# A change to a kernel

A Trainium2 kernel in raw Bass. Each change is traced through the code before it is run; then its result is given, and at the end why.

## The inputs

From the reference program:

~~~python
D_MODEL = 1024
BATCH = 1
SEQ = 1024
DEPTH = 1
CHUNK = 64
RET_HEADS = 8
RET_DQK = 64
RET_DV = 128
SB_HEADS = 8
SB_DH = 64
SB_BLOCK = 128
D_FF = 4 * D_MODEL
ROPE_BASE = 10000.0
EPS = 1e-6
RET_QK = RET_HEADS * RET_DQK
RET_V = RET_HEADS * RET_DV
SB_W = SB_HEADS * SB_DH
IN_SPLITS = (RET_QK, RET_QK, RET_V, RET_V, SB_W, SB_W, SB_W, D_MODEL, D_MODEL)
D_IN = 2 * RET_QK + 2 * RET_V + 3 * SB_W + 2 * D_MODEL
kernel_name = "hybrid_retention_stickbreaking_block"
_drawn_inputs = setup_inputs
def setup_inputs(seed: int = 0) -> dict:
    key = jax.random.key(seed)
    ks = jax.random.split(key, 18)
    nrm = jax.random.normal
    f32 = jnp.float32
    x = nrm(ks[0], (BATCH, SEQ, D_MODEL), f32)
    c = nrm(ks[1], (BATCH, D_MODEL), f32)
    offset = jax.random.randint(ks[2], (BATCH, 1), 0, 256, dtype=jnp.int32) * CHUNK
    positions = (offset + jnp.arange(SEQ, dtype=jnp.int32)[None, :]).astype(jnp.int32)
    ada_w = nrm(ks[3], (DEPTH, D_MODEL, 6 * D_MODEL), f32) * D_MODEL ** -0.5
    ada_b = 0.01 * nrm(ks[4], (DEPTH, 6 * D_MODEL), f32)
    pre_mix_g = 1.0 + 0.02 * nrm(ks[5], (DEPTH, D_MODEL), f32)
    post_mix_g = 1.0 + 0.02 * nrm(ks[6], (DEPTH, D_MODEL), f32)
    pre_ffn_g = 1.0 + 0.02 * nrm(ks[7], (DEPTH, D_MODEL), f32)
    post_ffn_g = 1.0 + 0.02 * nrm(ks[8], (DEPTH, D_MODEL), f32)
    w_in = nrm(ks[9], (DEPTH, D_MODEL, D_IN), f32) * D_MODEL ** -0.5
    ret_gn_g = 1.0 + 0.02 * nrm(ks[10], (DEPTH, RET_V), f32)
    w_ret_branch = nrm(ks[11], (DEPTH, RET_V, D_MODEL), f32) * RET_V ** -0.5
    w_sb_branch = nrm(ks[12], (DEPTH, SB_W, D_MODEL), f32) * SB_W ** -0.5
    w_out = nrm(ks[13], (DEPTH, D_MODEL, D_MODEL), f32) * D_MODEL ** -0.5
    w_ff1 = nrm(ks[14], (DEPTH, D_MODEL, D_FF), f32) * D_MODEL ** -0.5
    w_ff2 = nrm(ks[15], (DEPTH, D_FF, D_MODEL), f32) * D_FF ** -0.5
    return {"x": x, "c": c, "positions": positions, "ada_w": ada_w, "ada_b": ada_b,
            "pre_mix_g": pre_mix_g, "post_mix_g": post_mix_g, "pre_ffn_g": pre_ffn_g,
            "post_ffn_g": post_ffn_g, "w_in": w_in, "ret_gn_g": ret_gn_g,
            "w_ret_branch": w_ret_branch, "w_sb_branch": w_sb_branch, "w_out": w_out,
            "w_ff1": w_ff1, "w_ff2": w_ff2}
def setup_inputs(seed=0):
    import zlib
    import numpy as np
    out = dict(_drawn_inputs(seed))
    spreads = {}
    factors = {'ada_b': 3.199,
     'pre_mix_g': 3.441,
     'post_mix_g': 4.805,
     'pre_ffn_g': 53.121,
     'post_ffn_g': 81.11,
     'ret_gn_g': 60.729}
    for name, (base, spread) in spreads.items():
        noise = np.random.default_rng([zlib.crc32(name.encode()), seed]).standard_normal(out[name].shape)
        drawn = base * np.exp(spread * noise) if base else spread * noise
        out[name] = __import__('jax').numpy.asarray(drawn.astype(out[name].dtype))
    for name, factor in factors.items():
        out[name] = (out[name] * factor).astype(out[name].dtype)
    return out
~~~

## The kernel

This version passes the check below. Parts that the changes do not touch are left out, as marked.

~~~python
import math
from contextlib import ExitStack
import numpy as np
import concourse.bass as bass
from concourse import mybir
P = 128
D = 1024
S = 1024
T = S // P
KC = D // P
HALF = 512
CHUNK = 64
# ... lines 13 to 16 left out
PIECE = 2048
RAW = PIECE // 2
STICK_G, STICK_TILES = 2, 16
# ... lines 20 to 25 left out
PC_STICK = 0
PC_GATE = PC_STICK + 3 * STICK_G
PC_RET = PC_GATE + 3 * GATE_G
# ... lines 29 to 32 left out
TL_STICK = 1
TL_GATE = TL_STICK + STICK_G * STICK_TILES
# ... lines 35 to 47 left out
ADA_V = 8
# ... lines 49 to 71 left out
STICK_BESIDE = {
    0: ((2, 0, 8), (3, 0, 8)), 1: ((4, 0, 8), (5, 0, 8)), 2: ((6, 0, 8),), 3: ((7, 0, 8), (8, 0, 8)), 4: ((9, 0, 8),),
    5: ((10, 0, 4),), 6: ((10, 4, 8),), 7: ((11, 0, 8),), 8: ((12, 0, 4),), 9: ((12, 4, 8),), 10: ((13, 0, 8),),
    12: ((14, 0, 5),), 13: ((14, 5, 8), (15, 0, 3)), 14: ((15, 3, 8),), 15: ((16, 0, 4),), 16: ((16, 4, 8),), 17: ((17, 0, 4),),
    18: ((17, 4, 8),), 19: ((18, 0, 8),), 20: ((19, 0, 8),), 21: ((20, 0, 8),), 22: ((21, 0, 8),),
    24: ((22, 0, 5),), 25: ((22, 5, 8), (23, 0, 3)), 26: ((23, 3, 8),), 27: ((24, 0, 8),), 28: ((25, 0, 8),), 29: ((26, 0, 4),),
    30: ((26, 4, 8),), 31: ((27, 0, 8),), 32: ((28, 0, 4),), 33: ((28, 4, 8),), 34: ((29, 0, 8),),
# ... lines 79 to 85 stand in the diff
P1, P4, P6, P5, P7, P3, P2 = range(7)
P_FSLOT = (0, 1, 2, 0, 1, 2, 0)
P_WSLOT = (0, 1, 2, 3, 0, 1, 2)
H_ORDER = ((0, 0), (0, 1), (1, 0), (1, 1), (2, 0), (2, 1), (3, 1), (3, 0))
H_TOKENS = tuple((c, th) for th in range(2) for c in range(4))
# ... lines 91 to 95 left out
class Steps:
    def __init__(self, eng, sem):
        self.eng, self.sem, self.n, self.add = eng, sem, 0, None
    def __call__(self, instruction):
        self.n += 1
        instruction.then_inc(self.sem, 1)
        self.eng.wait_ge(self.sem, self.n if self.add is None else self.add + self.n)
    def enter(self, it, per):
        self.add, self.first, self.per = it * per, self.n, per
    def leave(self, turns):
        assert self.n - self.first == self.per, (self.n - self.first, self.per)
        self.n, self.add = self.first + turns * self.per, None
def build_block(nc, x, wstream, ada, ada_rows, smalls, pos, ident, maskd, dprime, adab, postg, out, m1_dram, mods, x2_dram):
# ... lines 109 to 112 left out
    with ctx:
        def sem(name):
            return ctx.enter_context(nc.semaphore(name))
        def sb(name, shape, dt, c=ctx):
            return c.enter_context(nc.sbuf_tensor(name, shape, dt))
        w_hi = sb("w_hi", [P, 2, PIECE], f32r)
        w_lo = sb("w_lo", [P, 2, PIECE], f32r)
        raw = sb("raw", [P, 2, RAW], f32)
        id_f = sb("id_f", [P, P], f32)
        sm = sb("sm", [P, C_END], f32)
        scale2 = sb("scale2", [P, KC], f32)
        shift2 = sb("shift2", [P, KC], f32)
        silu_c = sb("silu_c", [P, KC], f32)
        tiny = sb("tiny", [P, 96], f32)
        ones = sb("ones", [P, 1], f32)
# ... lines 128 to 133 left out
        with ExitStack() as c:
            ada_s = sb("ada_s", [P, 2 * ADA_V, D], f32, c)
        with ExitStack() as c:
            hid = sb("hid", [P, 4, S], f32, c)
            w2 = sb("w2", [P, 4, RAW], f32, c)
# ... lines 139 to 146 left out
        with ExitStack() as c:
# ... lines 148 to 152 left out
            pos_i = sb("pos_i", [P, T], i32, c)
            pos_f = sb("pos_f", [P, T], f32, c)
            msk_f = sb("msk_f", [P, P], f32, c)
# ... lines 156 to 158 left out
        with ExitStack() as c:
# ... lines 160 to 166 left out
            sg = sb("sg", [P, 2, 2, HALF], f32, c)
            uu = sb("uu", [P, 2, 2, HALF + 8], f32, c)
            id_b = sb("id_b", [P, P], bf16, c)
            msk_b = sb("msk_b", [P, P], bf16, c)
            ada_r = sb("ada_r", [P, ADA_RING, RAW], f32, c)
# ... lines 172 to 198 left out
        w_hi4, w_lo4 = (w[:, :, :].rearrange("p a (b n) -> p (a b) n", b=2) for w in (w_hi, w_lo))
# ... lines 200 to 209 left out
        ps = ctx.enter_context(nc.psum_tensor("ps", [P, 8, HALF], f32))
        pg = ps[:, 0:4, :]
        px = ps[:, 4:8, :]
        o_banks = ps[:, 3:5, 0:RET_DV]
        s_banks = ps[:, 5:7, 0:P]
        kv_bank = ps[:, 7, 0:2 * RET_DV]
        def chunk_bank(u):
            return ps[:, 2 + u % 6 if u < 8 else 4 + (u - 8) % 3, :]
        def x_slot(i):
            return xs[:, (i + 4) % T, :]
        def ada_bank(v, hv):
            return px[0:1, (0, 2, 0, 0)[v] + hv, :]
        def qk_bank(t):
            return ps[:, (6, 7, 0, 1, 2, 3, 6, 7)[t], 0:256]
        def tile_bank(n):
# ... lines 225 to 231 stand in the diff
        gemm_done = sem("gemm_done")
        ev_act, ev_dve = sem("ev_act"), sem("ev_dve")
        ada_sum, n1_sc = sem("ada_sum"), sem("n1_sc")
        ada_acc, ada_row_in = sem("ada_acc"), [sem(f"ada_row_in{n}") for n in range(ADA_RING)]
        ada_mm, ada_ev, mods_out = sem("ada_mm"), sem("ada_ev"), sem("mods_out")
        act_own, dve_own = sem("act_own"), sem("dve_own")
        ang_ready, trig_done = sem("ang_ready"), sem("trig_done")
        n1_root, n1_x, n1_tr, n1_split = sem("n1_root"), sem("n1_x"), sem("n1_tr"), sem("n1_split")
        ada_in = [sem(f"ada_in{n}") for n in range(ADA_V + 1)]
        qk_low, ada_half = sem("qk_low"), sem("ada_half")
        z_done, sg_done, scan_done, a_done = sem("z_done"), sem("sg_done"), sem("scan_done"), sem("a_done")
        at_tr, at_ready, av_done = sem("at_tr"), sem("at_ready"), sem("av_done")
        sbt_ready, sbt_split, pad_set = sem("sbt_ready"), sem("sbt_split"), sem("pad_set")
        m1_out, m1_in, cols_in, cols_ready = sem("m1_out"), sem("m1_in"), sem("cols_in"), sem("cols_ready")
        dp_in, rot_done, qk_tr, qkT_ready = [sem("dp_in0"), sem("dp_in1")], sem("rot_done"), sem("qk_tr"), sem("qkT_ready")
        kdec_done, s_done, st_ready, kv_done = sem("kdec_done"), sem("s_done"), sem("st_ready"), sem("kv_done")
        state_done, o_done, o_copied = sem("state_done"), sem("o_done"), sem("o_copied")
        rvar_ready, rroot_done, rnorm_done = sem("rvar_ready"), sem("rroot_done"), sem("rnorm_done")
        sig_done, r_tr, r_gated, r_hi_done, r_lo_done = (
            sem("sig_done"), sem("r_tr"), sem("r_gated"), sem("r_hi_done"), sem("r_lo_done"))
        gl_mm, mix_hi, mix_lo = sem("gl_mm"), sem("mix_hi"), sem("mix_lo")
        rows_in, gtg_ready, x_in = sem("rows_in"), sem("gtg_ready"), [sem("x_in_lo"), sem("x_in_hi"), sem("x_in_last")]
        y_root, x2_root, x2_ready, x2_out, n2_x, n2_tr, n2_sc, n2_split = (
            sem("y_root"), sem("x2_root"), sem("x2_ready"), sem("x2_out"), sem("n2_x"), sem("n2_tr"), sem("n2_sc"), sem("n2_split"))
        ff_sq, ff_hi, ff_lo, ff_s = sem("ff_sq"), sem("ff_hi"), sem("ff_lo"), sem("ff_s")
        w2_in, ff_whi, ff_wlo, ff_t, ff_ev = [sem(f"w2_in{b}") for b in range(4)], sem("ff_whi"), sem("ff_wlo"), sem("ff_t"), sem("ff_ev")
        fin_root, fin_x2 = sem("fin_root"), sem("fin_x2")
        fin_ready, out_done, rows2_in = sem("fin_ready"), sem("out_done"), sem("rows2_in")
        gtg2_ready = sem("gtg2_ready")
        block = ctx.enter_context(nc.Block())
        @block.sync
        def _(sp):
            def load(src, slot, after):
                if after is not None:
                    sp.wait_ge(*after)
                sp.dma_start(raw[:, slot, :], src).then_inc(raw_full[slot], 16)
            xv = x.rearrange("(t p) d -> p t d", p=P)
            def x_load(n, lo, hi):
# ... lines 270 to 275 stand in the diff
            x_load(1, 2, 4)
            for n in range(ADA_V - 1):
                ada_load(n, 2 * n, 2 * n + 2)
            for n in range(ADA_V - 1, ADA_V + 1):
                ada_load(n, n + 7, n + 8)
            def piece_in(n):
                for h in range(2):
                    load(wstream[2 * n + h, :, :], h, (w_split, 4 * n + 2 * h - 2))
            def ada_rows_in(lo, hi):
                for m in range(lo, hi):
                    if m >= ADA_RING:
                        sp.wait_ge(ada_acc, m - ADA_RING + 1)
                    sp.dma_start(ada_r[:, m % ADA_RING, :], ada_rows[m, :, :]).then_inc(ada_row_in[m % ADA_RING], 16)
# ... lines 289 to 291 left out
            for n in range(2, PC_GATE + 3):
                piece_in(n)
            ada_rows_in(0, 6)
            piece_in(PC_GATE + 3)
            ada_rows_in(6, 12)
            piece_in(PC_GATE + 4)
            ada_rows_in(12, 19)
            piece_in(PC_GATE + 5)
            ada_rows_in(19, 26)
            piece_in(PC_GATE + 6)
            ada_rows_in(26, 32)
            with sp.Fori(PC_GATE + 7, PC_FF) as n:
# ... lines 304 to 308 left out
            def ff_second(g, b, after):
                sp.wait_ge(*after)
                sp.dma_start(w2[:, b, :], unit(g, 4 + b)).then_inc(w2_in[b], 16)
# ... lines 312 to 315 left out
            sp.wait_ge(gemm_done, TL_FF)
            sp.dma_start(xb[:, 3, :], x.rearrange("(t p) d -> p t d", p=P)[:, 7, :]).then_inc(x_in[2], 16)
            for b in range(4):
                ff_second(0, b, (gemm_done, TL_FF))
            with sp.Fori(1, FF_G) as g:
# ... lines 321 to 328 left out
            for t in range(T):
                sp.wait_ge(fin_ready, t + 1)
                sp.dma_start(ov[:, t, :], y[:, t, :]).then_inc(out_done, 16)
            sp.wait_ge(out_done, 16 * T)
        @block.gpsimd
        def _(pool):
            def piece(n, use, slot, free):
                if free is not None:
                    pool.wait_ge(gemm_done, free)
                for h in range(2):
                    part = slice(h * RAW, (h + 1) * RAW)
                    pool.wait_ge(raw_full[h], 16 * use)
                    nc.gpsimd.tensor_tensor(w_hi[:, slot, part], raw[:, h, :], zero[:, 0:1].broadcast_to([P, RAW]), ALU.add).then_inc(w_split, 1)
                    pool.wait_ge(w_split, 4 * n + 2 * h + 1)
                    nc.gpsimd.tensor_tensor(w_lo[:, slot, part], raw[:, h, :], w_hi[:, slot, part].bitcast(f32),
# ... lines 344 to 355 stand in the diff
                piece(PC_GATE + j, RAW_GATE // 2 + j + 1, j % 2, TL_GATE + free)
            with pool.Fori(0, RET_G // 2) as g:
                for j, slot, free in ((0, 0, -4), (1, 1, 0), (2, 0, 8), (3, 1, 16), (4, 0, 20), (5, 1, 28)):
                    piece(PC_RET + 6 * g + j, RAW_RET // 2 + 6 * g + j + 1, slot,
                          TL_RET + 2 * RET_TILES * g + free)
            with pool.Fori(0, MERGE_G) as g:
                for j, slot, free in ((0, 0, -4), (1, 1, 0)):
                    piece(PC_MERGE + 2 * g + j, RAW_MERGE // 2 + 2 * g + j + 1, slot,
                          TL_MERGE + MERGE_TILES * g + free)
            for j in range(5):
                piece(PC_OUT + j, RAW_OUT // 2 + j + 1, j % 2, TL_OUT + OUT_TILES * (j - 1))
            for j in range(5, OUT_G):
                for h in range(2):
                    part = slice(h * RAW, (h + 1) * RAW)
                    pool.wait_ge(out_whi, 2 * (j - 5) + h + 1)
                    nc.gpsimd.tensor_tensor(w_lo[:, j % 2, part], raw[:, h, :], w_hi[:, j % 2, part].bitcast(f32),
# ... lines 372 to 377 left out
            def ff_group(g):
# ... lines 379 to 400 left out
                for c in range(2):
                    low(g, FF_UNITS + c, c, raw[:, c, :])
                pool.wait_ge(ff_wlo, FF_UNITS * g + FF_UNITS + 2)
            for c in range(4):
                low(0, c, c, raw[:, c % 2, :])
            ff_group(0)
            with pool.Fori(1, FF_G - 1) as g:
                for c in range(2, 4):
                    low(g, c, c, raw[:, c - 2, :])
                ff_group(g)
            for c in range(2, 4):
                low(FF_G - 1, c, c, raw[:, c - 2, :])
# ... lines 413 to 417 left out
        def _(pe):
            def tile(outp, lhs, rhs, chunks, sem=gemm_done, ready=None):
# ... lines 420 to 426 left out
                last.then_inc(sem, 1)
            def piece_T(n, slot, xh, xl, free, banks=pg, chunks=KC, cols=256, order=TT, after=None):
                pe.wait_ge(w_split, 4 * n + 4)
                for j, (m, th) in enumerate(order):
                    if free(j) is not None:
                        pe.wait_ge(*free(j))
                    tile(banks[:, j % 4, :],
                         lambda k: tuple(w[:, slot, k * cols + m * P:k * cols + (m + 1) * P] for w in (w_hi, w_lo)),
# ... lines 435 to 438 left out
            def piece_N(n, slot, xh, xl, free, chunks=KC, cols=256, after=None, tiles=range(T), bank=lambda t: pg[:, t % 4, 0:256], ready=None):
                pe.wait_ge(w_split, 4 * n + 4)
                for t in tiles:
                    if free(t) is not None:
                        pe.wait_ge(*free(t))
                    tile(bank(t),
                         lambda k: (xh[:, k, t * P:(t + 1) * P], xl[:, k, t * P:(t + 1) * P]),
                         lambda k: tuple(w[:, slot, k * cols:(k + 1) * cols] for w in (w_hi, w_lo)),
                         chunks, ready=ready if t == tiles[0] else None)
# ... lines 448 to 454 stand in the diff
                if u in (0, 8):
                    pe.wait_ge(n1_x, 4 * (th + 1))
                if u in (6, 7):
                    pe.wait_ge(n1_split, 2 * (u - 5))
                if u >= 11:
                    pe.wait_ge(n1_split, 2 * (u - 2))
                for q in range(4):
                    last = nc.tensor.transpose(chunk_bank(u)[:, q * P:(q + 1) * P],
                                               x_slot(4 * th + q)[:, c * P:(c + 1) * P], id_f[:, :])
                last.then_inc(n1_tr, 1)
            def ada_columns(v, rows_, vector, start, stop):
                for c in range(KC):
                    last = nc.tensor.matmul(ps[:, 0, v * KC + c:v * KC + c + 1], rows_[:, c * P:(c + 1) * P], vector,
                                            start=(start and c == 0), stop=stop, skip_group_check=True)
                return last
            def ada_slice(n):
                v, k = divmod(n, ADA_V)
# ... lines 472 to 491 stand in the diff
                return nc.tensor.matmul(outp, lo, r_hi_, start=False, stop=stop)
            def scores(U):
                G, k = divmod(U, N_UNITS)
                i, b0, b1, diagonal = UNITS[k]
                w = (b1 - b0) * P
# ... lines 497 to 508 left out
                if diagonal:
                    for h in range(2):
                        nc.tensor.matmul(z_bank(2 * U + h, w)[:, w - P:w], id_b[:, :], msk_b[:, :], start=False, stop=True).then_inc(z_done, 1)
            def weights_transposed(U):
# ... lines 513 to 516 left out
                for h in range(2):
                    for b in range(b1 - b0):
                        last = nc.tensor.transpose(px[:, h, b * P:(b + 1) * P], sg[:, U % 2, h, b * P:(b + 1) * P], id_f[:, :])
# ... lines 520 to 538 left out
            def stick_tile(n, k0=0, k1=KC):
                kind, at, tok = STICK_TILE[n]
                piece = 3 * (at // 2) + 2 * (at % 2) if kind in "qk" else 3 * at + 1 if kind == "v" else PC_GATE
                slot = piece % 2
                if k0 == 0:
                    pe.wait_ge(w_split, 4 * piece + 4)
                    if n >= 4:
                        pe.wait_ge(*((ev_act, EA_STICK + n - 1) if STICK_TILE[n - 2][0] in "va" else (qk_low, LOW_AFTER[n - 1])))
                for k in range(k0, k1):
                    if kind == "v":
                        l, r_ = ((a[:, k, tok * P:(tok + 1) * P] for a in (a_hi, a_lo)), (w[:, slot, k * 256:(k + 1) * 256] for w in (w_hi, w_lo)))
                    else:
                        m, th = ("qk".index(kind), tok) if kind in "qk" else TT[tok]
                        l, r_ = ((w[:, slot, k * 256 + m * P:k * 256 + (m + 1) * P] for w in (w_hi, w_lo)),
# ... lines 553 to 556 left out
            def gate_tile(j):
                m, th = TT[j]
                pe.wait_ge(w_split, 4 * (PC_GATE + 1) + 4)
# ... lines 560 to 563 left out
                tile(pg[:, j, :], lambda k: tuple(w[:, 1, k * 256 + m * P:k * 256 + (m + 1) * P] for w in (w_hi, w_lo)),
# ... lines 565 to 588 left out
            def ada_row(v):
# ... lines 590 to 592 left out
                for hv in range(2):
                    last = nc.tensor.matmul(ada_bank(v, hv), ones[:, 0:1], acc[:, v, hv, :], start=True, stop=True)
                last.then_inc(ada_mm, 1)
            for g in range(GATE_G):
                ea, ev = EA_GATE + 8 * g, EV_GATE + 8 * g
                n = PC_GATE + 3 * g
# ... lines 599 to 610 left out
            def ret_group(g, sub, it):
                ea, ev = EA_RET + 8 * g, EV_RET + 12 * g
                n = PC_RET + 3 * g
                def qk_transposed(i):
# ... lines 615 to 617 left out
                    for m in range(2):
                        last = nc.tensor.transpose(px[:, i % 2, m * P:(m + 1) * P], qk[:, i, m * P:(m + 1) * P], id_f[:, :])
# ... lines 620 to 634 left out
                def g_steps(lo, hi):
                    for step in range(lo, hi):
                        (m, th), k = TT[step // KC], step % KC
                        out_ = pg[:, step // KC, :]
                        (wh, wl), (xh, xl) = ((a[:, sub, k * 256 + m * P:k * 256 + (m + 1) * P] for a in (w_hi, w_lo)),
# ... lines 640 to 673 left out
            def r_transposed(g, u):
# ... lines 675 to 678 left out
                for q in range(4):
                    last = nc.tensor.transpose(px[:, u % 2, q * P:(q + 1) * P],
                                               qk[:, 4 * th + q, h * P:(h + 1) * P], id_f[:, :])
# ... lines 682 to 693 left out
            def h2_transposed(u):
# ... lines 695 to 698 left out
                for q in range(4):
                    src = xb[:, q, c * P:(c + 1) * P] if th else x_lo[:, 2 * q + c // 4, (c % 4) * P:(c % 4 + 1) * P]
                    last = nc.tensor.transpose(px[:, u % 4, q * P:(q + 1) * P], src, id_f[:, :])
# ... lines 702 to 755 left out
            def ff_last(g):
                ev = FF_EVS * g
                ff_hidden(g, H_TOKENS)
                for n in range(16):
                    t, d = divmod(n, 2)
                    bank = ps[:, (n + 4) % 8, :]
# ... lines 762 to 783 left out
                    last.then_inc(gemm_done, 1)
            ff_group(0)
            with pe.Fori(1, FF_G - 1) as g:
                ff_group(g)
            ff_last(FF_G - 1)
# ... lines 789 to 801 stand in the diff
                own(nc.scalar.activation(sq[:, :], x_slot(i), ACT.Square, scale=D ** -0.5, accum_out=tiny[:, i:i + 1]))
            def root_x(th):
                nc.scalar.activation(tiny[:, 16 + 4 * th:20 + 4 * th], tiny[:, 4 * th:4 * th + 4], ACT.Sqrt,
                                     bias=tiny[:, 91:92]).then_inc(n1_root, 1)
            def scale_x(u):
                c = u % KC
                act.wait_ge(n1_tr, u + 1)
                nc.scalar.activation(chunk_bank(u), chunk_bank(u), ACT.Identity, bias=shift1[:, c:c + 1],
                                     scale=scale1[:, c:c + 1]).then_inc(n1_sc, 1)
# ... lines 811 to 819 stand in the diff
                if 2 <= u < 6:
                    square_x(u + 2)
            root_x(1)
            def high(n):
                kind, at, tok = STICK_TILE[n]
                bank = tile_bank(n)
                act.wait_ge(gemm_done, TL_STICK + n + 1)
                if kind == "v":
                    nc.scalar.activation(vs[:, at, tok, :, :].rearrange("p a d -> p (a d)"), bank[:, 0:256], ACT.Copy).then_inc(ev_act, 1)
                elif kind == "a":
                    m, th = TT[tok]
                    nc.scalar.activation(m1s[:, m, th * HALF:(th + 1) * HALF], bank, ACT.Sigmoid).then_inc(ev_act, 1)
# ... lines 832 to 840 stand in the diff
            for u in CHUNKS_AFTER[1]:
                scale_x(u)
            for U in range(ALL_UNITS + 3):
                if U >= 3 and (U - 3) % N_UNITS in LAST_UNIT:
                    G, k = divmod(U - 3, N_UNITS)
                    i = UNITS[k][0]
                    act.wait_ge(av_done, T * G + i + 1)
                    nc.scalar.activation(sbt_f[:, G, i * P:(i + 1) * P], px[:, 2, 0:P], ACT.Copy).then_inc(sbt_ready, 1)
                if 2 <= U < ALL_UNITS + 2:
# ... lines 850 to 852 left out
                    nc.scalar.activation(aT[:, :, 0:w], px[:, 0:2, 0:w], ACT.Copy).then_inc(at_ready, 1)
                if U < ALL_UNITS:
                    _, b0, b1, _ = UNITS[U % N_UNITS]
                    w = (b1 - b0) * P
                    for h in range(2):
                        z = z_bank(2 * U + h, w)
                        act.wait_ge(z_done, 2 * U + h + 1)
                        nc.scalar.activation(uu[:, U % 2, h, HALF - w:HALF], z, ACT.Sigmoid, scale=-1.0).then_inc(sg_done, 1)
                        nc.scalar.activation(sg[:, U % 2, h, 0:w], z, ACT.Sigmoid).then_inc(sg_done, 1)
                if late is not None:
                    piece_high(late, 1)
                    late = None
                for n, _, k1 in STICK_BESIDE.get(U, ()):
                    if k1 == KC:
                        high(n)
                        if n in SLOT_FREE:
                            piece_high(SLOT_FREE[n], 0)
# ... lines 870 to 872 left out
            def row_out(v):
                act.wait_ge(ada_mm, 1 + v + 1)
                for hv in range(2):
                    nc.scalar.activation(acc[0:1, v, hv, :], ada_bank(v, hv), ACT.Copy).then_inc(ada_ev, 1)
# ... lines 877 to 895 left out
            def ret_group(g, sub):
                act.dma_start(dp[:, sub, :, :], dprime[ds(g, 1), :, :, :].rearrange("a p h n -> (a p) h n")).then_inc(dp_in[sub], 16)
                tl = TL_RET + RET_TILES * g
                for i in range(T):
                    act.wait_ge(gemm_done, tl + 8 + i + 1)
                    nc.scalar.activation(vr[:, i, :], pg[:, i % 4, 0:256], ACT.Copy).then_inc(ev_act, 1)
                    act.wait_ge(qk_tr, 8 * g + i + 1)
                    nc.scalar.activation(qkT[:, i, :], px[:, i % 2, 0:256], ACT.Copy).then_inc(qkT_ready, 1)
                for i in range(T):
                    act.wait_ge(o_done, 8 * g + i + 1)
                    nc.scalar.activation(qk[:, i, :].rearrange("p (h n) -> p h n", h=2),
                                         o_banks, ACT.Copy).then_inc(o_copied, 1)
                act.wait_ge(rvar_ready, 2 * g + 2)
                nc.scalar.activation(tiny[:, 48:64], tiny[:, 32:48], ACT.Sqrt).then_inc(rroot_done, 1)
# ... lines 910 to 914 left out
                for u in range(4):
                    th, h = divmod(u, 2)
                    act.wait_ge(r_gated, 4 * g + u + 1)
                    nc.scalar.activation(r_hi[:, ds(2 * g + h, 1), th * HALF:(th + 1) * HALF].rearrange("p a n -> p (a n)"),
                                         wide[:, u % 2, :], ACT.Copy).then_inc(r_hi_done, 1)
# ... lines 920 to 930 left out
            for u, (c, cols) in enumerate(MIX):
                act.wait_ge(gl_mm, 2 + (12 if u < 6 else 14 if u < 8 else 16))
                nc.scalar.activation(a_hi[:, c, cols], m1[:, c, cols], ACT.Copy).then_inc(mix_hi, 1)
# ... lines 934 to 941 left out
            def root_mean_square(src, mean, root, sem, squares=scratch):
                own(nc.scalar.activation(squares, src, ACT.Square, scale=D ** -0.5, accum_out=mean))
                nc.scalar.activation(root, mean, ACT.Sqrt, bias=tiny[:, 91:92]).then_inc(sem, 1)
            def square_y(t):
                act.wait_ge(ev_act, EA_OUT + (16 if t < 4 else 29 + t - 4))
                root_mean_square(y[:, t, :], tiny[:, t:t + 1], tiny[:, 16 + t:17 + t], y_root)
            def square_x2(t):
                act.wait_ge(x2_ready, t + 1)
                act.dma_start(x2_dram[:, t, :], y[:, t, :]).then_inc(x2_out, 16)
                root_mean_square(y[:, t, :], tiny[:, 8 + t:9 + t], tiny[:, 24 + t:25 + t], x2_root)
            def scale_h2(u):
                c = u % KC
                act.wait_ge(n2_tr, u + 1)
                nc.scalar.activation(px[:, u % 4, :], px[:, u % 4, :], ACT.Identity, bias=shift2[:, c:c + 1],
                                     scale=scale2[:, c:c + 1]).then_inc(n2_sc, 1)
            def out_high(j, h):
                act.wait_ge(raw_full[h], 16 * (RAW_OUT // 2 + j + 1))
                act.wait_ge(gemm_done, TL_OUT + OUT_TILES * (j - 1))
                nc.scalar.activation(w_hi[:, j % 2, h * RAW:(h + 1) * RAW], raw[:, h, :], ACT.Copy).then_inc(out_whi, 1)
            def ff_high(c):
                act.wait_ge(raw_full[c % 2], 16 * (RAW_FF // 2 + c // 2 + 1))
                act.wait_ge(gemm_done, TL_FF - 4 if c < 2 else TL_FF)
                nc.scalar.activation(w_hi4[:, c, :], raw[:, c % 2, :], ACT.Copy).then_inc(ff_whi, 1)
            act.wait_ge(cols_ready, 1)
            for e in range(OUT_TILES * OUT_G):
# ... lines 967 to 971 left out
                nc.scalar.activation(y[:, 4 * (e // 16) + q, p * 256:(p + 1) * 256], pg[:, e % 4, 0:256], ACT.Copy).then_inc(ev_act, 1)
# ... lines 973 to 1001 left out
            def w_high(slot, src, free, *ready):
                act.wait_ge(*ready)
                act.wait_ge(gemm_done, free)
                nc.scalar.activation(w_hi4[:, slot, :], src, ACT.Copy).then_inc(ff_whi, 1)
            def w_first(g, c):
                w_high(c, raw[:, c % 2, :], TL_FF + FF_TILES * g + C_FREE[c], raw_full[c % 2], 16 * (RAW_FF // 2 + c // 2 + 1) + 32 * g)
# ... lines 1008 to 1014 left out
            def ff_group(g):
# ... lines 1016 to 1019 left out
                def f_high(i, src, *ready):
                    act.wait_ge(*ready)
                    act.wait_ge(gemm_done, tl + F_FREE[i])
                    nc.scalar.activation(f_hi[:, P_FSLOT[i], :, :], src, ACT.Copy).then_inc(ff_hi, 1)
# ... lines 1024 to 1060 left out
            def ff_last(g):
                tl = TL_FF + FF_TILES * g
                def f_high(dst, src, free, sq):
                    act.wait_ge(ff_sq, 8 * g + sq)
                    act.wait_ge(gemm_done, free)
                    nc.scalar.activation(dst, src, ACT.Copy).then_inc(ff_hi, 1)
# ... lines 1067 to 1092 left out
            for t in range(T):
                act.wait_ge(ff_ev, FF_EVS * (FF_G - 1) + 2 * t + 2)
                root_mean_square(y[:, t, :], tiny[:, t:t + 1], tiny[:, 16 + t:17 + t], fin_root, t4)
        @block.vector
        def _(dve):
            own = Steps(dve, dve_own)
            V = nc.vector
            dve.sem_inc(gl_mm, 2)
            V.memset(ones[:, :], 1.0)
# ... lines 1102 to 1110 stand in the diff
            dve.wait_ge(c_ready, 2)
            for i in range(T):
                last = V.tensor_scalar(ang[:, i, :], sm[:, C_FREQ:C_FREQ + 32], pos_f[:, i:i + 1], None, ALU.mult)
            own(last)
            big = 1.5 * 2.0 ** 23
            own(V.tensor_scalar(angk[:, :, :], ang[:, :, :], 1.0 / (2 * math.pi), big, ALU.mult, ALU.add))
            own(V.tensor_scalar(angk[:, :, :], angk[:, :, :], big, None, ALU.subtract))
            rest = 2 * math.pi
            for bits in (6, 15, 24, 40):
                part = math.floor(rest * 2.0 ** bits) / 2.0 ** bits if bits < 40 else float(np.float32(rest))
                rest -= part
                own(V.scalar_tensor_tensor(ang[:, :, :], angk[:, :, :], -part, ang[:, :, :], ALU.mult, ALU.add))
            pi = float(np.nextafter(np.float32(math.pi), np.float32(0)))
# ... lines 1124 to 1143 stand in the diff
                    last = V.scalar_tensor_tensor(sums, ada_s[:, n, :], silu_c[:, k:k + 1], sums, ALU.mult, ALU.add)
# ... lines 1145 to 1151 stand in the diff
            V.tensor_tensor(shift1[:, :], ps[:, 0, KC:2 * KC], sm[:, C_ADAB:C_ADAB + 8], ALU.add).then_inc(ada_ev, 1)
            def split_x(u):
                th, c = divmod(u, KC)
                cols = slice(th * HALF, (th + 1) * HALF)
                dve.wait_ge(n1_sc, u + 1)
                V.tensor_copy(a_hi[:, c, cols], chunk_bank(u)).then_inc(n1_split, 1)
                dve.wait_ge(n1_split, 2 * u + 1)
# ... lines 1159 to 1165 stand in the diff
                dve.wait_ge(ev_act, EA_STICK + n + 1)
                V.scalar_tensor_tensor(qk_lo[at % 2][:, m, cols], tile_bank(n), 1.0 if m else SB_DH ** -0.5,
                                       qk_hi[at % 2][:, m, cols].bitcast(f32), ALU.mult, ALU.subtract).then_inc(qk_low, 1)
            low(0)
            low(1)
# ... lines 1171 to 1173 left out
            for U in range(ALL_UNITS):
# ... lines 1175 to 1183 left out
                for h in range(2):
                    run = uu[:, slot, h, HALF - w:HALF if diagonal else HALF + 1][:, ::-1]
                    dve.wait_ge(sg_done, 4 * U + 2 * h + 1)
                    V.tensor_tensor_scan(run, run, run, 1.0, ALU.mult, ALU.bypass).then_inc(scan_done, 1)
# ... lines 1188 to 1192 left out
                V.tensor_tensor(sg[:, slot, :, 0:w], sg[:, slot, :, 0:w], uu[:, slot, :, HALF - w + 1:HALF + 1], ALU.mult).then_inc(a_done, 1)
# ... lines 1194 to 1203 left out
            def ada_step(m):
# ... lines 1205 to 1207 left out
                for e in range(2):
# ... lines 1209 to 1214 left out
                    if k == 0:
                        last = V.tensor_scalar(sums, part, silu_c[:, 0:1], None, ALU.mult)
                    else:
                        last = V.scalar_tensor_tensor(sums, part, silu_c[:, k:k + 1], sums, ALU.mult, ALU.add)
                    last.then_inc((ada_half, ada_acc)[e], 1)
            dve.wait_ge(at_tr, ALL_UNITS)
            for g in range(GATE_G):
                for m in range(12, 28) if g else range(4):
                    ada_step(m)
                for j in range(8):
# ... lines 1225 to 1228 left out
                    V.tensor_tensor(dst, pg[:, j % 4, :], dst, ALU.mult).then_inc(ev_dve, 1)
# ... lines 1230 to 1232 left out
            def ret_group(g, sub, it):
# ... lines 1234 to 1236 left out
                for i in range(T):
# ... lines 1238 to 1242 left out
                    V.tensor_tensor(dst, psum4(i), cos, ALU.mult)
                    V.tensor_tensor(tmp, psum4(i)[:, :, ::-1, :], sin, ALU.mult).then_inc(ev_dve, 1)
# ... lines 1245 to 1248 left out
                for i in range(T):
                    dve.wait_ge(qk_tr, 8 * g + i + 1)
                    for h in range(2):
                        part = qk[:, i, P + 64 * h:P + 64 * h + 64]
                        last = V.tensor_scalar(part, part, sm[:, ds(C_KDEC + 2 * g + h, 1)], None, ALU.mult)
# ... lines 1254 to 1263 left out
                for i in range(T):
# ... lines 1265 to 1267 left out
                    V.tensor_tensor(st_sb[:, i % 2, :, :], s_banks, dp[:, sub, :, :], ALU.mult).then_inc(st_ready, 1)
                    if i < T - 1:
# ... lines 1270 to 1272 left out
                        else:
# ... lines 1274 to 1276 left out
                            V.scalar_tensor_tensor(state[:, i % 2, :], state[:, (i - 1) % 2, :], sm[:, ds(C_CHUNK + g, 1)], kv_bank,
                                                   ALU.mult, ALU.add).then_inc(state_done, 1)
# ... lines 1279 to 1281 left out
                own(last)
                V.tensor_tensor(mv[:, :, :, 0], st6[:, :, :, 1], st6[:, :, :, 4], ALU.add)
                V.tensor_tensor(dev, st6[:, :, :, 1], st6[:, :, :, 4], ALU.subtract)
                own(V.tensor_tensor(mv[:, :, :, 1], st6[:, :, :, 2], st6[:, :, :, 5], ALU.add))
                V.tensor_scalar(mv[:, :, :, 0], mv[:, :, :, 0], 0.5, None, ALU.mult)
                own(V.scalar_tensor_tensor(dev, dev, 0.25, dev, ALU.mult, ALU.mult))
                own(V.scalar_tensor_tensor(mv[:, :, :, 1], mv[:, :, :, 1], 1.0 / RET_DV, dev, ALU.mult, ALU.add))
                for h in range(2):
                    V.tensor_scalar(tiny[:, 32 + 8 * h:40 + 8 * h], mv[:, h, :, 1], sm[:, ds(C_ROW2 + 2 * g + h, 1)], EPS,
                                    ALU.mult, ALU.add).then_inc(rvar_ready, 1)
                dve.wait_ge(rroot_done, g + 1)
                own(V.reciprocal(tiny[:, 64:80], tiny[:, 48:64]))
                for h in range(2):
                    last = V.tensor_scalar(tiny[:, 64 + 8 * h:72 + 8 * h], tiny[:, 64 + 8 * h:72 + 8 * h],
                                           sm[:, ds(C_ROW + 2 * g + h, 1)], None, ALU.mult)
                own(last)
                for i in range(T):
                    for h in range(2):
                        part = qk[:, i, h * P:(h + 1) * P]
                        V.tensor_scalar(part, part, mv[:, h, i, 0:1], tiny[:, 64 + 8 * h + i:65 + 8 * h + i],
                                        ALU.subtract, ALU.mult).then_inc(rnorm_done, 1)
                for j in range(4):
                    m, th = TT[j]
                    dve.wait_ge(sig_done, 4 * g + j + 1)
                    V.scalar_tensor_tensor(gT[:, m, th * HALF:(th + 1) * HALF], pg[:, j % 4, :], sm[:, ds(C_GN + 2 * g + m, 1)],
                                           wide[:, j % 2, :], ALU.mult, ALU.mult).then_inc(ev_dve, 1)
# ... lines 1308 to 1314 left out
                for u in range(4):
# ... lines 1316 to 1321 left out
                    V.tensor_tensor(wide[:, u % 2, :], px[:, u % 2, :], gT[:, h, th * HALF:(th + 1) * HALF], ALU.mult).then_inc(r_gated, 1)
# ... lines 1323 to 1326 left out
            with dve.Fori(0, RET_G // 2) as it:
                own.enter(it, 12)
                for sub in range(2):
                    ret_group(2 * it + sub, sub, it)
            own.leave(RET_G // 2)
            def merge(g, after=None):
                for j in range(4):
# ... lines 1334 to 1338 left out
                    V.tensor_tensor(gate[:, j % 2, :], px[:, j, :], gate[:, j % 2, :], ALU.mult).then_inc(ev_dve, 1)
# ... lines 1340 to 1349 left out
            own(V.tensor_tensor(scale2[:, :], scale2[:, :], sm[:, C_ADAB + 32:C_ADAB + 40], ALU.add))
            own(V.scalar_tensor_tensor(scale2[:, :], scale2[:, :], 1.0, sm[:, C_PREFFN:C_PREFFN + KC], ALU.add, ALU.mult))
            V.tensor_tensor(shift2[:, :], shift2[:, :], sm[:, C_ADAB + 24:C_ADAB + 32], ALU.add).then_inc(cols_ready, 1)
# ... lines 1353 to 1357 left out
            own(V.tensor_tensor(gtg1, gtg1, x_hi[:, 0:2, :], ALU.add))
            V.tensor_tensor(gtg1, gtg1, x_hi[:, 2:4, :], ALU.mult).then_inc(gtg_ready, 1)
# ... lines 1360 to 1362 left out
            def add_y(t):
                dve.wait_ge(y_root, t + 1)
                own(V.reciprocal(tiny[:, 32 + t:33 + t], tiny[:, 16 + t:17 + t]))
                own(V.scalar_tensor_tensor(halves(y[:, t, :]), halves(y[:, t, :]), tiny[:, 32 + t:33 + t], gtg1, ALU.mult, ALU.mult))
# ... lines 1367 to 1369 left out
            def norm_x2(t):
                dve.wait_ge(x2_root, t + 1)
                dve.wait_ge(x2_ready, t + 1)
                own(V.reciprocal(tiny[:, 40 + t:41 + t], tiny[:, 24 + t:25 + t]))
                if t == 4:
                    dve.wait_ge(gemm_done, TL_FF)
                V.tensor_scalar(halves(xb[:, t - 4, :]) if t >= 4 else x_tile(t), halves(y[:, t, :]),
                                tiny[:, 40 + t:41 + t], None, ALU.mult).then_inc(n2_x, 1)
# ... lines 1378 to 1389 left out
            def second_gate_row():
                dve.wait_ge(rows2_in, 48)
                own(V.tensor_tensor(gtg2[:, :], gtg2[:, :], adab2, ALU.add))
                V.tensor_tensor(gtg2[:, :], gtg2[:, :], postg2, ALU.mult).then_inc(gtg2_ready, 1)
                dve.wait_ge(gtg2_ready, 1)
            def finish(t):
                dve.wait_ge(fin_root, t + 1)
                own(V.reciprocal(tiny[:, 32 + t:33 + t], tiny[:, 16 + t:17 + t]))
                own(V.scalar_tensor_tensor(y[:, t, :], y[:, t, :], tiny[:, 32 + t:33 + t], gtg2[:, :], ALU.mult, ALU.mult))
# ... lines 1399 to 1401 left out
            def ff_group(g):
# ... lines 1403 to 1407 left out
                def evict(i, t, bank, th, d, op, before):
                    dst = y[:, 4 * th + t, d * HALF:(d + 1) * HALF]
                    dve.wait_ge(gemm_done, tl + 8 + 4 * i + t + 1)
                    if first and before == ev:
                        if op == ALU.subtract:
                            V.tensor_scalar(dst, bank, -1.0, None, ALU.mult).then_inc(ff_ev, 1)
# ... lines 1414 to 1454 left out
            def ff_last(g):
# ... lines 1456 to 1460 left out
                for n in range(16):
# ... lines 1462 to 1464 left out
                    V.tensor_tensor(dst, dst, ps[:, (n + 4) % 8, :], ALU.add).then_inc(ff_ev, 1)
# ... lines 1466 to 1472 left out
def weight_pieces(w_in, w_ret, w_sb, w_out, w_ff1, w_ff2):
# ... lines 1474 to 1479 left out
    ps = []
    for g in range(STICK_G):
        a, b = 256 * g, 256 * g + 128
        ps += [tall(w_in, (at["qs"] + a, 128), (at["ks"] + a, 128)), tall(w_in, (at["vs"] + a, 256)),
               tall(w_in, (at["qs"] + b, 128), (at["ks"] + b, 128))]
    for g in range(GATE_G):
        ps += [tall(w_in, (at["as"] + 512 * g + 256 * j, 256)) for j in range(2)] + [flat(w_sb, 0, 512 * g)]
    for g in range(RET_G):
        ps += [tall(w_in, (at["qr"] + 128 * g, 128), (at["kr"] + 128 * g, 128)),
               tall(w_in, (at["vr"] + 256 * g, 256)), tall(w_in, (at["gr"] + 256 * g, 256))]
    for g in range(MERGE_G):
        ps += [tall(w_in, (at["ar"] + 256 * g, 256)), tall(w_ret, (256 * g, 256))]
    ps += [tall(w_out, (256 * g, 256)) for g in range(4)] * 2
    for g in range(FF_G):
        units = [w_ff1[:, a:a + P].reshape(KC, P, P).transpose(1, 0, 2).reshape(P, RAW) for a in range(512 * g, 512 * g + 512, P)]
        units += [w_ff2[a:a + 256, d:d + HALF].reshape(2, P, HALF).transpose(1, 0, 2).reshape(P, RAW)
                  for a in (512 * g, 512 * g + 256) for d in (0, HALF)]
        ps += [np.concatenate(units[j:j + 2], axis=1) for j in range(0, 8, 2)]
# ... lines 1498 to 1513 left out
def kernel(x, c, positions, ada_w, ada_b, pre_mix_g, post_mix_g, pre_ffn_g, post_ffn_g,
# ... lines 1515 to 1517 left out
    A = lambda a: np.asarray(a)
# ... lines 1519 to 1522 left out
    smalls = np.concatenate([cols(A(c)[0]), cols(A(pre_mix_g)[0]), cols(A(pre_ffn_g)[0])] + [cols(ab[v]) for v in range(6)]
# ... lines 1524 to 1549 left out
~~~

## The check

Each version is built for the chip and then run in the instruction-level simulator with its race detector on. The run must end, and the outputs must be finite and agree with the reference within bounds. A version can fail by a data race, a semaphore race, a deadlock, NaN or inf, wrong values, a read of memory that it has not written, or a refusal by the build. The simulator fills memory that was never written with NaN and refuses most reads of bytes that still belong to an earlier tile.

## Change 1, to the kernel above

~~~diff
--- before.py
+++ after.py
@@ -79,7 +79,7 @@
     36: ((30, 0, 5),), 37: ((30, 5, 8), (31, 0, 3)), 38: ((31, 3, 8),), 39: ((32, 0, 4),), 40: ((32, 4, 8),), 41: ((33, 0, 4),),
     42: ((33, 4, 8),), 43: ((34, 0, 4),), 44: ((34, 4, 8),), 45: ((35, 0, 4),), 46: ((35, 4, 8),)}
 CHUNKS_AFTER = {1: (8, 9, 10), 2: (11, 12, 13), 3: (14, 15)}
-ADA_PE = (2, 5, 8, 11, 14, 15)
+ADA_PE = (2, 10)
 ADA_RING = 3
 ADA_ORDER = (1, 0, 2, 4, 3, 5)
 TT = ((0, 0), (1, 0), (0, 1), (1, 1))
@@ -225,7 +225,7 @@
             return ps[:, n, :] if n < 2 else ps[:, 3, :] if n % 2 == 0 else ps[:, 7, :]
         def z_bank(x, w):
             return ps[:, x % 3, 0:w]
-        smalls_in, x_rows_in, c_ready = sem("smalls_in"), [sem(f"x_rows_in{n}") for n in range(6)], sem("c_ready")
+        smalls_in, masks_in, n1_recip, x_rows_in, c_ready = sem("smalls_in"), sem("masks_in"), sem("n1_recip"), [sem(f"x_rows_in{n}") for n in range(6)], sem("c_ready")
         raw_full = [sem("raw_full0"), sem("raw_full1")]
         zero_set = sem("zero_set")
         w_split, stick_whi, out_whi = sem("w_split"), sem("stick_whi"), sem("out_whi")
@@ -270,6 +270,8 @@
                 sp.dma_start(xs[:, (lo + 4) % T:(hi + 3) % T + 1, :], xv[:, lo:hi, :]).then_inc(x_rows_in[n], 16)
             def ada_load(n, lo, hi):
                 sp.dma_start(ada_s[:, lo:hi, :], ada[lo:hi, :, :].rearrange("k p n -> p k n")).then_inc(ada_in[n], 16)
+            sp.dma_start(sm[:, :], smalls[:, :]).then_inc(smalls_in, 16)
+            sp.dma_start(pos_i[:, :], pos[:, :]).then_inc(smalls_in, 16)
             load(wstream[0, :, :], 0, None)
             load(wstream[1, :, :], 1, None)
             x_load(0, 0, 2)
@@ -344,12 +346,10 @@
                                             ALU.subtract).then_inc(w_split, 1)
             nc.gpsimd.memset(zero[:, :], 0.0).then_inc(zero_set, 1)
             pool.wait_ge(zero_set, 1)
-            piece(0, 1, 0, TL_STICK)
-            piece(1, 2, 1, TL_STICK)
-            for n in range(2, PC_GATE + 2):
+            for n in range(PC_GATE + 2):
                 for h in range(2):
                     part = slice(h * RAW, (h + 1) * RAW)
-                    pool.wait_ge(stick_whi, 2 * (n - 2) + h + 1)
+                    pool.wait_ge(stick_whi, 2 * n + h + 1)
                     nc.gpsimd.tensor_tensor(w_lo[:, n % 2, part], raw[:, h, :], w_hi[:, n % 2, part].bitcast(f32),
                                             ALU.subtract).then_inc(w_split, 2)
             for j, free in ((2, 4), (3, 8), (4, 16), (5, 20)):
@@ -448,7 +448,7 @@
                     if after:
                         after(t)
             pe.sem_inc(gemm_done, 1)
-            pe.wait_ge(smalls_in, 64)
+            pe.wait_ge(masks_in, 32)
             pe.wait_ge(dve_own, 1)
             def x_transposed(u):
                 th, c = divmod(u, KC)
@@ -472,20 +472,21 @@
                 if n == 2:
                     pe.wait_ge(c_ready, 2)
                 pe.wait_ge(ada_in[n // 2 if n < 15 else 8], 16)
-                return ada_columns(v, ada_s[:, n, :], silu_c[:, k:k + 1], n == 2, n == 15)
+                return ada_columns(v, ada_s[:, n, :], silu_c[:, k:k + 1], n == 2, False)
             def ada_summed(v):
-                pe.wait_ge(ada_sum, 6 if v == 0 else 10)
-                return ada_columns(v, sg[:, v, :, :].rearrange("p h n -> p (h n)"), ones[:, 0:1], False, v == 0)
+                pe.wait_ge(ada_sum, 7 if v == 0 else 14)
+                return ada_columns(v, sg[:, v, :, :].rearrange("p h n -> p (h n)"), ones[:, 0:1], False, True)
             ada_slice(2)
             for u in range(6):
                 x_transposed(u)
-            ada_slice(5)
+            def keep_busy(n):
+                for q in range(n):
+                    nc.tensor.transpose(ps[:, 1, q % 4 * P:(q % 4 + 1) * P], x_slot(q % 4)[:, 0:P], id_f[:, :])
             ada_summed(0)
-            ada_slice(8)
-            ada_slice(11)
-            ada_slice(14)
-            ada_summed(1)
-            ada_slice(15).then_inc(ada_mm, 1)
+            ada_slice(10)
+            keep_busy(20)
+            ada_summed(1).then_inc(ada_mm, 1)
+            keep_busy(12)
             def passes(outp, hi, lo, r_hi_, r_lo_, start, stop):
                 nc.tensor.matmul(outp, hi, r_hi_, start=start, stop=False)
                 nc.tensor.matmul(outp, hi, r_lo_, start=False, stop=False)
@@ -789,13 +790,16 @@
         @block.scalar
         def _(act):
             own = Steps(act, act_own)
-            act.dma_start(sm[:, :], smalls[:, :]).then_inc(smalls_in, 16)
-            act.dma_start(pos_i[:, :], pos[:, :]).then_inc(smalls_in, 16)
-            act.dma_start(id_f[:, :], ident[:, :]).then_inc(smalls_in, 16)
-            act.dma_start(msk_f[:, :], maskd[:, :]).then_inc(smalls_in, 16)
-            act.wait_ge(smalls_in, 64)
+            act.dma_start(id_f[:, :], ident[:, :]).then_inc(masks_in, 16)
+            act.dma_start(msk_f[:, :], maskd[:, :]).then_inc(masks_in, 16)
+            act.wait_ge(smalls_in, 32)
             nc.scalar.activation(silu_c[:, :], sm[:, C_C:C_C + KC], ACT.Sigmoid).then_inc(c_ready, 1)
             act.wait_ge(dve_own, 1)
+            def piece_high(n, h):
+                act.wait_ge(raw_full[h], 16 * (n + 1))
+                nc.scalar.activation(w_hi[:, n % 2, h * RAW:(h + 1) * RAW], raw[:, h, :], ACT.Copy).then_inc(stick_whi, 1)
+            piece_high(0, 0)
+            piece_high(0, 1)
             def square_x(i):
                 if i in (0, 2) or i >= 4:
                     act.wait_ge(x_rows_in[i // 2 if i < 4 else i - 2], 16)
@@ -811,9 +815,14 @@
             for i in range(4):
                 square_x(i)
             root_x(0)
+            act.wait_ge(n1_recip, 1)
+            for i in range(4):
+                nc.scalar.activation(x_slot(i), x_slot(i), ACT.Copy, scale=tiny[:, 24 + i:25 + i]).then_inc(n1_x, 1)
             act.wait_ge(ang_ready, 2)
             nc.scalar.activation(sinT[:, :, :], ang[:, :, :], ACT.Sin).then_inc(trig_done, 1)
             nc.scalar.activation(cosT[:, :, :], angk[:, :, :], ACT.Sin, bias=tiny[:, 90:91], scale=-1.0).then_inc(trig_done, 1)
+            piece_high(1, 0)
+            piece_high(1, 1)
             act.wait_ge(ada_ev, 2)
             for u in range(KC):
                 scale_x(u)
@@ -832,9 +841,6 @@
                 else:
                     nc.scalar.activation(qk_hi[at % 2][:, "qk".index(kind), tok * HALF:(tok + 1) * HALF], bank, ACT.Copy,
                                          scale=SB_DH ** -0.5 if kind == "q" else 1.0).then_inc(ev_act, 1)
-            def piece_high(n, h):
-                act.wait_ge(raw_full[h], 16 * (n + 1))
-                nc.scalar.activation(w_hi[:, n % 2, h * RAW:(h + 1) * RAW], raw[:, h, :], ACT.Copy).then_inc(stick_whi, 1)
             late = None
             high(0)
             high(1)
@@ -1102,9 +1108,7 @@
             V.memset(tiny[:, 90:91], math.pi / 2)
             V.memset(tiny[:, 91:92], EPS)
             own(V.memset(uu[:, :, :, HALF:HALF + 1], 1.0))
-            dve.wait_ge(smalls_in, 64)
-            V.tensor_copy(id_b[:, :], id_f[:, :])
-            own(V.tensor_copy(msk_b[:, :], msk_f[:, :]))
+            dve.wait_ge(smalls_in, 32)
             own(V.tensor_copy(pos_f[:, :], pos_i[:, :]))
             dve.wait_ge(c_ready, 1)
             V.tensor_tensor(silu_c[:, :], silu_c[:, :], sm[:, C_C:C_C + KC], ALU.mult).then_inc(c_ready, 1)
@@ -1124,20 +1128,20 @@
             V.tensor_scalar(ang[:, :, :], ang[:, :, :], pi, -pi, ALU.min, ALU.max).then_inc(ang_ready, 1)
             dve.wait_ge(ang_ready, 1)
             V.scalar_tensor_tensor(angk[:, :, :], ang[:, :, :], -1.0, ang[:, :, :], ALU.mult, ALU.max).then_inc(ang_ready, 1)
-            def norm_x(th):
+            dve.wait_ge(masks_in, 32)
+            V.tensor_copy(id_b[:, :], id_f[:, :])
+            own(V.tensor_copy(msk_b[:, :], msk_f[:, :]))
+            def recip_x(th):
                 dve.wait_ge(n1_root, th + 1)
-                a = 4 * th
-                own(V.reciprocal(tiny[:, 24 + a:28 + a], tiny[:, 16 + a:20 + a]))
-                for i in range(a, a + 4):
-                    V.tensor_scalar(x_slot(i), x_slot(i), tiny[:, 24 + i:25 + i], None, ALU.mult).then_inc(n1_x, 1)
+                V.reciprocal(tiny[:, 24 + 4 * th:28 + 4 * th], tiny[:, 16 + 4 * th:20 + 4 * th]).then_inc(n1_recip, 1)
             done = 0
             for n in range(2 * ADA_V):
                 if n in ADA_PE:
                     continue
                 v, k = divmod(n, ADA_V)
                 sums = sg[:, v, :, :].rearrange("p h n -> p (h n)")
-                dve.wait_ge(ada_in[n // 2], 16)
-                if k == 0 or n == 9:
+                dve.wait_ge(ada_in[n // 2 if n < 15 else 8], 16)
+                if k == 0:
                     last = V.tensor_scalar(sums, ada_s[:, n, :], silu_c[:, k:k + 1], None, ALU.mult)
                 else:
                     dve.wait_ge(ada_sum, done)
@@ -1145,7 +1149,7 @@
                 last.then_inc(ada_sum, 1)
                 done += 1
                 if n == 1:
-                    norm_x(0)
+                    recip_x(0)
             dve.wait_ge(ada_mm, 1)
             own(V.tensor_tensor(scale1[:, :], ps[:, 0, 0:KC], sm[:, C_ADAB + 8:C_ADAB + 16], ALU.add))
             V.scalar_tensor_tensor(scale1[:, :], scale1[:, :], 1.0, sm[:, C_PREMIX:C_PREMIX + KC], ALU.add, ALU.mult).then_inc(ada_ev, 1)
@@ -1159,7 +1163,10 @@
                 V.tensor_tensor(a_lo[:, c, cols], chunk_bank(u), a_hi[:, c, cols].bitcast(f32), ALU.subtract).then_inc(n1_split, 1)
             for u in range(KC):
                 split_x(u)
-            norm_x(1)
+            recip_x(1)
+            dve.wait_ge(n1_recip, 2)
+            for i in range(4, T):
+                V.tensor_scalar(x_slot(i), x_slot(i), tiny[:, 24 + i:25 + i], None, ALU.mult).then_inc(n1_x, 1)
             def low(n):
                 kind, at, tok = STICK_TILE[n]
                 m, cols = "qk".index(kind), slice(tok * HALF, (tok + 1) * HALF)
~~~

### Trace

1. Hunks in order.
 - `ADA_PE` becomes `(2, 10)`.
 - New semaphores `masks_in` and `n1_recip`.
 - SP issues the `sm` and `pos_i` loads ahead of `raw`, on `smalls_in`.
 - Pool no longer rounds pieces 0 and 1. Its low-part loop starts at n = 0, with waits `2 * n + h + 1` on `stick_whi`.
 - PE waits `masks_in` 32. `ada_slice` and `ada_summed` get new flags and counts (7 and 14), and `keep_busy` adds transposes into bank 1.
 - ACT loads only `id_f` and `msk_f`, waits `smalls_in` 32, rounds pieces 0 and 1 into `w_hi`, and scales `x_slot(0..3)`.
 - DVE waits `smalls_in` 32, writes `id_b` and `msk_b` later, keeps only the reciprocal for the first half, and sums seven slices per vector.

2. Loads. `smalls_in` now collects 16 from `sm` and 16 from `pos_i`, so 32 is the full count of both. `masks_in` collects 16 from each of `id_f` and `msk_f`, again 32. The Trainium skill's DMA page says only the full increment means the data landed, and each wait is for the full total. ACT reads `sm[:, C_C:...]` after 32. DVE reads `pos_i` after 32 and `id_f`/`msk_f` after `masks_in` 32. PE uses `id_f` after `masks_in` 32. No printed wait still asks `smalls_in` for 64.

3. Can the later read of `msk_f` meet a reuse of its bytes? The DVE copy stands before the first write of `sg`, as it did. ACT's `sq` writes were already unordered with that read, so nothing new there. `ang` and `angk` are now written before the copy. Their declarations are not among the printed lines, so sharing with `msk_f` is neither shown nor excluded. `id_b` and `msk_b` had to outlive `ang`, `pos_f` and `sg` in the earlier order too, since `scores` reads `id_b` and `msk_b`. Writing them later overwrites nothing that the earlier order left intact.

4. `own` counts. The DVE sequence is uu, `pos_f`, the `ang` steps, then `msk_b`. `Steps` counts at each call, and `enter` takes the current `n`, so losing the two `own(V.reciprocal...)` of `norm_x` shifts the numbers together. The absolute waits printed are `dve_own` 1 on PE and ACT, still met by the uu memset, after `ones`, `tiny[:, 90:92]` and uu.

5. Pieces 0 and 1.
 - ACT: `piece_high(0, 0)`, `(0, 1)`, `(1, 0)`, `(1, 1)` bring `stick_whi` to 1, 2, 3, 4. Pool waits 1, 2, 3, 4 for n = 0, 1, then 5 and 6 for n = 2, matching the next pair from ACT.
 - `w_split` rises by 2 per half, so piece 0 ends at 4 and piece 1 at 8. PE's `4 * piece + 4` gives 4 and 8.
 - SP's wait for piece 1 is `4 * 1 + 2 * h - 2`, which is 2 and 4: the low part of each half of piece 0. That low part follows ACT's read of the same `raw` half by `stick_whi`, so both readers have finished before the reload.
 - Pool's read of `raw` has no direct `raw_full` wait, but ACT waited for `raw_full[h]` 16 or 32 before the increment.
 - The removed `gemm_done` wait of `TL_STICK` = 1 was met by `pe.sem_inc(gemm_done, 1)` and guarded no earlier reader of `w_hi`.

6. Could ACT hang at `piece_high(1, 0)`? It needs `raw_full[0]` 32, so SP must issue piece 1, which needs `w_split` 2, which needs `stick_whi` 1 from `piece_high(0, 0)`, earlier on ACT. The printed SP loads before it have no waits on ACT. The SP lines around the piece 1 load are left out, so the chain rests on the printed formula for piece n.

7. First half of x.
 - ACT: squares 0..3, `root_x(0)` (`n1_root` 1), wait `n1_recip` 1.
 - DVE: after n = 1, waits `n1_root` 1, writes `tiny[:, 24:28]`, increments `n1_recip`.
 - Before that DVE needs `c_ready` 1 (ACT, earlier), `masks_in` (DMAs issued first on ACT) and `ada_in[0]`. No cycle.
 - ACT reads `tiny[:, 24 + i:25 + i]` after the wait and rewrites `x_slot(i)` after its own squares were waited through `own`. The `[P, 1]` scale operand is a form the ScalarE page gives, with fp32 in SBUF throughout.

8. `n1_x` is now incremented by two engines. Can PE's wait for 4 be met by DVE's increments? DVE's come after `split_x(7)`, which waits `n1_sc` 8, which needs ACT's `scale_x(7)` after `n1_tr` 8, which needs PE already past that wait at u = 0. So 4 can only be ACT's four, and 8 is the total of both. For the second half, `recip_x(1)` waits `n1_root` 2 and DVE waits `n1_recip` 2 before using `tiny[:, 28:32]`. ACT's wait for 1 can only be the first reciprocal.

9. Slices on DVE. n runs 0, 1, 3, 4, 5, 6, 7 (seven), then 8, 9, 11, 12, 13, 14, 15 (fourteen). n = 0 and n = 8 initialise `sg[:, 0]` and `sg[:, 1]` by `k == 0`; n = 3 waits 2, n = 9 waits 8, n = 15 waits 13. `ada_in`: slice 13 uses index 6, slice 14 index 7, slice 15 index 8. The SP loads are `ada_load(6, 12, 14)`, `ada_load(7, 14, 15)` and `ada_load(8, 15, 16)`, so all match. No slice is missed or counted twice.

10. Bank 0 sums. `ada_slice(2)` has start at c = 0, which per the PSUM page clears the bank's bits. Columns 1..7 then overwrite, and `ada_summed(0)` adds. `ada_slice(10)` finds columns 8..15 clear and overwrites; `ada_summed(1)` adds and raises `ada_mm`. PE's waits of 7 and 14 equal the counts of step 9. The stop flag has no effect on the bits, and `skip_group_check=True` remains. Partial sums therefore survive.

11. `keep_busy` writes bank 1. Who else uses it then? `chunk_bank` gives banks 2..7, and the ada columns are in bank 0. `tile_bank(1)` is bank 1, but its matmuls come later on PE, and `high(1)` reads after `gemm_done`. The clears by these transposes stay in bank 1, so the open sum in bank 0 is untouched. The source `x_slot(q % 4)` was completed before PE passed `n1_x` 4. Later PE transposes of u = 6 and 7 read the same tiles, so no writer gains an earlier chance. DVE's second-half scaling writes xs slots 0..3, while these reads are of slots 4..7.

12. Bank 0 read by DVE after `ada_mm` 1 while PE runs `keep_busy(12)`: different banks, no collision. Reads of `ada_s` by DVE end before `ada_sum` 14, hence before `ada_mm`, the same point where PE's reads used to end.

13. Weighing. Every count closes with the producers shown. The riskiest new access is the ACT write of `x_slot(0..3)` with `n1_x` shared, closed by the chain `n1_tr` 8, `n1_sc` 8, `split_x`. What remains is the unseen layout of `msk_f` against `ang`, and the left-out SP lines. The forecast is a pass.

Verdict before the run: it passes the check (chance of passing: 83 in 100).

### Result

The version passed the check. It also gave the right result on a Trainium2 chip.

## Why change 1 passed

A near version failed with a data race:

~~~text
RaceCondition: Single-core race (core 0)
READ(ada_s) without proper synchronization with prior op WRITE(ada_s) that updates ada_in8 to 16, but this READ only waited on ada_in8 >= 0. The prior op is SDMA packets on HWDGE queue of SP (qSPDynamicHW) engines 0,1,2,3,4,5,6,7,8,9,10,11,12,13,14,15 (#14 on engine 0).
Prior Instruction I-66 :  SP DMACopy out=[dt.float32@ada_s_set+15360:[[16384, 128], [1, 1024]]] in=[dt.float32@ada_set+1966080:[[1024, 128], [1, 1024]]] queue=qSPDynamicHW mode=Copy oob_is_err=True cce_op=AluOpType.bypass single_packet=False ant_dge_precooked=True  update:S[ada_in8]+=16
[cut]
~~~

From that version to this one:

~~~diff
--- before.py
+++ after.py
@@ -1141,5 +1141,5 @@
                 v, k = divmod(n, ADA_V)
                 sums = sg[:, v, :, :].rearrange("p h n -> p (h n)")
-                dve.wait_ge(ada_in[n // 2], 16)
+                dve.wait_ge(ada_in[n // 2 if n < 15 else 8], 16)
                 if k == 0:
                     last = V.tensor_scalar(sums, ada_s[:, n, :], silu_c[:, k:k + 1], None, ALU.mult)
~~~

The easiest place to break is the new owner of slice 15. `ADA_PE = (2, 10)` moves slices 14 and 15 from PE to DVE. `ada_s` arrives as seven two-slice loads on `ada_in[0]` to `ada_in[6]`, then slice 14 alone on `ada_in[7]` and slice 15 alone on `ada_in[8]`. The DVE loop therefore waits on `ada_in[n // 2 if n < 15 else 8]`, the index that `ada_slice` already used on PE.

The near version kept `ada_in[n // 2]`. For n = 15 that is `ada_in[7]`, which only covers slice 14. The message names the unprotected write: I-66 writes `ada_s_set+15360`, and 15360 = 15 * 1024 is slice 15. It updates `ada_in8`, on which the read had waited only for 0. The part of the message shown does not print the reading instruction, but PE now reads only slices 2 and 10, so the read of slice 15 is the DVE sum of n = 15, whose wait is the one line that differs.

The old index was safe before the change because DVE skipped 14 and 15, and PE read slice 15 behind `ada_in[8]`.

The deciding rule is in the code and the message: the reader must be ordered after the completion of its own load, for example by a wait on the semaphore that this load increments, as here, or behind an engine that waited on it, as Pool's read of `raw` is behind ACT's. The Trainium skill's DMA page supports it: completion is not FIFO per issuing engine, and only the full 16 shows that a load has landed.

The trace in hindsight. The forecast was right. Step 9 decided it: slice 13 uses index 6, slice 14 index 7 and slice 15 index 8, matched to `ada_load(7, 14, 15)` and `ada_load(8, 15, 16)`. It treated this as one match among several, and step 13 named the shared `n1_x` as the riskiest access instead. The recounts hold: seven sums per vector, waits 2, 8 and 13, `ada_sum` 7 and 14, `stick_whi` 1 to 4, `w_split` 4 and 8. Steps 3 and 6 rested on left-out lines, the layout of `msk_f` beside `ang` and the load of piece 1. The pass settles both for the simulator, and the chip result was also right.

To carry over. When work on loaded slices moves to another engine, map each newly taken slice to the load that writes it and the semaphore which that load increments, above all where the last loads are split more finely than the rest.
